# A change to a kernel

A Trainium2 kernel in raw Bass. Each change is traced through the code before it is run; then its result is given, and at the end why.

## The inputs

From the reference program:

~~~python
D_MODEL = 2048
BATCH = 1
SEQ = 256
DEPTH = 1
DEC_BATCH = 8
DEC_SEQ = 8
PAST_LEN = 2048
PAGE_SIZE = 128
MIX_WIDTH = D_MODEL // 2
RWKV_HEAD_DIM = 64
RWKV_HEADS = MIX_WIDTH // RWKV_HEAD_DIM
DECAY_RANK = 64
AAA_RANK = 64
GATE_RANK = 128
SGU_CHUNK = 128
SGU_GROUPS = 8
SGU_GROUP_DIM = MIX_WIDTH // SGU_GROUPS
XATTN_HEADS = 4
XATTN_HEAD_DIM = MIX_WIDTH // XATTN_HEADS
MEM_LEN = 256
N_BRANCH = 3
D_FF = 11 * D_MODEL // 4
CONV_WIDTH = 3
RMS_EPS = 1e-6
LN_EPS = 1e-5
GN_EPS = 64e-5
N_SHIFT = 3 * MIX_WIDTH + DECAY_RANK + AAA_RANK + GATE_RANK
N_IN = N_SHIFT + 2 * MIX_WIDTH + MIX_WIDTH + N_BRANCH * D_MODEL
kernel_name = 'rwkv7_sgu_memxattn_gated_hybrid_step'
_drawn_inputs = setup_inputs
def setup_inputs(seed: int = 0) -> dict:
    key = jax.random.key(seed)
    ks = iter(jax.random.split(key, 48))
    f32 = jnp.float32
    L, D, W, F2 = DEPTH, D_MODEL, MIX_WIDTH, 2 * D_FF
    nrm = lambda shape, s: jax.random.normal(next(ks), shape, f32) * s
    gain = lambda shape: 1.0 + nrm(shape, 0.05)
    return {
        'x_prompt': nrm((BATCH, SEQ, D), 1.0),
        'x_sample': nrm((DEC_BATCH, DEC_SEQ, D), 1.0),
        'mem_prompt': nrm((BATCH, MEM_LEN, D), 1.0),
        'state_wkv': nrm((L, DEC_BATCH, RWKV_HEADS, RWKV_HEAD_DIM, RWKV_HEAD_DIM), 0.3),
        'state_shift': nrm((L, DEC_BATCH, N_SHIFT), 1.0),
        'cache_mem_k': nrm((L, DEC_BATCH, MEM_LEN, XATTN_HEADS, XATTN_HEAD_DIM), 1.0),
        'cache_mem_v': nrm((L, DEC_BATCH, MEM_LEN, XATTN_HEADS, XATTN_HEAD_DIM), 1.0),
        'state_ffn_conv': nrm((L, DEC_BATCH, CONV_WIDTH - 1, F2), 1.0),
        'g_pre_mix': gain((L, D)),
        'w_in': nrm((L, D, N_IN), D ** -0.5),
        'mu_shift': jax.random.uniform(next(ks), (L, N_SHIFT), f32),
        'w0': jax.random.uniform(next(ks), (L, W), f32, -5.0, -0.5),
        'w_decay': nrm((L, DECAY_RANK, W), DECAY_RANK ** -0.5),
        'a0': nrm((L, W), 0.5),
        'w_aaa': nrm((L, AAA_RANK, W), AAA_RANK ** -0.5),
        'w_gate': nrm((L, GATE_RANK, W), GATE_RANK ** -0.5),
        'k_k': 0.85 + nrm((L, W), 0.05),
        'k_a': gain((L, W)),
        'r_k': nrm((L, RWKV_HEADS, RWKV_HEAD_DIM), 0.1),
        'lnx_w': gain((L, W)),
        'lnx_b': nrm((L, W), 0.02),
        'sgu_g': gain((L, W)),
        'sgu_b': nrm((L, W), 0.02),
        'w_s': nrm((L, SGU_GROUPS, SGU_CHUNK, SGU_CHUNK), SGU_CHUNK ** -0.5),
        'b_s': 1.0 + nrm((L, SGU_GROUPS, SGU_CHUNK), 0.1),
        'g_mem': gain((L, D)),
        'w_mem_k': nrm((L, D, W), D ** -0.5),
        'w_mem_v': nrm((L, D, W), D ** -0.5),
        'w_branch': nrm((L, N_BRANCH, W, D), W ** -0.5),
        'w_out': nrm((L, D, D), D ** -0.5),
        'g_post_mix': gain((L, D)),
        'g_pre_ffn': gain((L, D)),
        'w_up': nrm((L, D, F2), D ** -0.5),
        'conv_w': nrm((L, CONV_WIDTH, F2), CONV_WIDTH ** -0.5),
        'conv_b': nrm((L, F2), 0.02),
        'w_down': nrm((L, D_FF, D), D_FF ** -0.5),
        'g_post_ffn': gain((L, D)),
    }
def setup_inputs(seed=0):
    import zlib
    import numpy as np
    out = dict(_drawn_inputs(seed))
    spreads = {}
    factors = {'lnx_b': 6.371, 'sgu_b': 2.835, 'conv_b': 3.433}
    for name, (base, spread) in spreads.items():
        noise = np.random.default_rng([zlib.crc32(name.encode()), seed]).standard_normal(out[name].shape)
        drawn = base * np.exp(spread * noise) if base else spread * noise
        out[name] = __import__('jax').numpy.asarray(drawn.astype(out[name].dtype))
    for name, factor in factors.items():
        out[name] = (out[name] * factor).astype(out[name].dtype)
    return out
~~~

## The kernel

This version passes the check below. Parts that the changes do not touch are left out, as marked.

~~~python
from contextlib import ExitStack, contextmanager
import concourse.bass as bass
from concourse import mybir
F32 = mybir.dt.float32
F32R = mybir.dt.float32r
ALU = mybir.AluOpType
ACT = mybir.ActivationFunctionType
AX_X = mybir.AxisListType.X
ds = bass.ds
P = 128
D = 2048
KD = D // P
TP, NB, TB = 256, 8, 8
TS = NB * TB
T = TP + TS
W = D // 2
KW = W // P
HD = 64
NH = W // HD
NSH = 3 * W + 64 + 64 + 128
KSH = NSH // P
CH = 64
NCK = TP // CH
NC = NCK + 1
XT_ = T + 24
# ... lines 26 to 48 left out
for _name, _n in PARAMS:
# ... lines 50 to 52 left out
class Prog:
    def __init__(self, eng, sem, own):
        self.eng, self.sem, self.own, self.n, self.k, self.i = eng, sem, own, {}, {}, 0
# ... lines 56 to 59 left out
    def do(self, ins, name=None):
        name = name or self.own
        ins.then_inc(self.sem(name), 1)
        self.n[name] = self.n.get(name, 0) + 1
        self.eng.wait_ge(self.sem(name), self.value(name))
    @contextmanager
    def loop(self, start, end, per):
        with self.eng.Fori(start, end) as i:
            first = {m: self.n.get(m, 0) for m in per}
            self.k, self.i = dict(per), i
            for m in per:
                self.n[m] = first[m] - per[m] * start
            before = dict(self.n)
            yield i
            got = {m: self.n[m] - before.get(m, 0) for m in self.n if self.n[m] != before.get(m, 0)}
            assert got == {m: v for m, v in per.items() if v}, (got, per)
        self.k = {}
        for m in per:
            self.n[m] = first[m] + per[m] * (end - start)
def hybrid_step(nc, A, O):
    ctx = ExitStack()
    with ctx:
        sems = {}
        def S(name):
            if name not in sems:
                sems[name] = ctx.enter_context(nc.semaphore(name))
            return sems[name]
        def sb(name, shape, dt=F32):
# ... lines 88 to 98 left out
        qr = sb("q", [P, KW * XT_])
# ... lines 100 to 106 left out
        m_bd = sb("m_bd", [P, CH])
        m_ad = sb("m_ad", [P, CH])
        m_bo = sb("m_bo", [P, CH])
        m_in = sb("m_in", [P, NC, CH])
        m_st = sb("m_st", [P, NC, CH])
        m_e8 = sb("m_e8", [P, NB])
        m_sc = sb("m_scan", [P, T])
        bank = [ctx.enter_context(nc.psum_tensor(f"bank{i}", [P, 512], F32)) for i in range(8)]
# ... lines 115 to 121 left out
        def c5(ap):
            return ap.rearrange("p (c t) -> p c t", c=NC)
# ... lines 124 to 142 left out
        def load_unit(sp, src, c, k=0, i=0):
# ... lines 144 to 155 left out
        def hi_unit(act, c, k=0, i=0, pk=None):
# ... lines 157 to 160 left out
            act.activation(hi[c % NS][:, :], raw[c % 2][:, :], ACT.Copy).then_inc(S("hi_done"), 1)
# ... lines 162 to 175 left out
        def pe_group_steps(pe, u, t, xh, xl, units, uk=0, tk=0, i=0, chunks=None):
            for h in range(units):
                pe.wait_ge(S("hi_done"), lin(u + h + 1, uk, i))
                s = (u + h) % NS
                for c in range(2):
# ... lines 181 to 183 left out
                    for k in range(8):
                        if chunks and c == 0 and k % 4 == 0:
                            pe.wait_ge(S(chunks), 2 * h + k // 4 + 1)
# ... lines 187 to 203 left out
        def tile_ready(eng, u, pk=0, i=0, part=2):
            eng.wait_ge(S("parts"), lin(parts_of(u) if part == 2 else parts_of(u) - 2 + part, pk, i))
# ... lines 206 to 212 left out
        last_t = rwr[:, KSH * T:KSH * T + 234]
# ... lines 214 to 219 left out
        m_id = sb("m_id", [P, CH])
# ... lines 221 to 265 left out
        def sp_memory(sp):
            sp.dma_start(gm_row, A["g_mem"].rearrange("(r p) -> r p", p=P)).then_inc(S("gm_in"), 16)
# ... lines 268 to 276 left out
        def sp_parameters(sp, part):
            row, count = 0, 0
            for name, n in PARAMS:
                src = A[name].rearrange("(r p) -> r p", p=P)
                k, at = n // P, 0
                while at < k:
                    m = min(k - at, P - row % P)
                    c = 128 * (row // P)
                    if count // 7 == part:
                        sp.dma_start(wk[row % P:row % P + m, c:c + 128], src[at:at + m, :]).then_inc(S("par_in"), 16)
# ... lines 287 to 295 left out
        def sp_x(sp, k):
            if k < 2:
                sp.dma_start(x_tok[k], A["x_prompt"][128 * k:128 * k + 128, :]).then_inc(S(f"x_in{k}"), 16)
            else:
                sp.dma_start(x_tok[2], A["x_sample"]).then_inc(S("x_in2"), 16)
        n_par, row = 2, 0
        for name, n in PARAMS:
            at, k = 0, n // P
            while at < k:
                m = min(k - at, P - row % P)
                n_par, at, row = n_par + 1, at + m, row + m
# ... lines 307 to 341 left out
        def bc(ap, n):
            return ap.rearrange("p (a o) -> p a o", o=1).broadcast_to([ap.shape[0], ap.shape[1], n])
# ... lines 344 to 503 left out
        def mem_pool(pool):
            for t in range(8):
                pool.wait_ge(S(f"tile_out{t % 4}"), t // 4 + 1)
                g, tt = t // 2, t % 2
                dst = O["mem_k"] if g < 2 else O["mem_v"]
# ... lines 509 to 516 left out
        RW_ORDER = (12, 0, 4, 8, 1, 2, 3, 5, 6, 7, 9, 10, 11)
# ... lines 518 to 531 left out
        AT_STEP, _n = {}, 0
# ... lines 533 to 548 left out
        def beside_act(act):
            def unit(n):
                hi_unit(act, U_W + n + 2)
            def group(g):
                for c in range(2):
                    b = (T_W + 2 * g + c) % 4
                    tile_ready(act, U_W + 2 * g + 1, part=c + 1)
                    if g < 4:
                        act.activation(q[:, 2 * g + c, 0:T], bank[b][:, 0:T], ACT.Copy).then_inc(S(f"tile_out{b}"), 1)
# ... lines 558 to 567 left out
        def beside_dve(dve):
            def unit(n):
                lo_unit(dve, U_W + n + 2)
            def group(g):
                for c in range(2) if g >= 4 else ():
# ... lines 573 to 579 left out
                    dve.scalar_tensor_tensor(out=s8[:, :, 1:TB], in0=p8[:, :, 0:TB - 1], scalar=mu, in1=s8[:, :, 1:TB],
                                             op0=ALU.mult, op1=ALU.add)
                    dve.scalar_tensor_tensor(out=s8[:, :, 0], in0=p8[:, :, 0], scalar=keep_mu[:, k:k + 1], in1=s8[:, :, 0],
                                             op0=ALU.mult, op1=ALU.add).then_inc(S(f"tile_out{b}"), 1)
            return Beside(2, unit, group)
# ... lines 585 to 591 stand in the diff
        v_t, t_a2, t_b2, alp_t = v_, t_x, be, t_bo
        step_ = wk[:, 3584:3776]
        sam = wk[:, 8 * T:8 * T + 512].rearrange("p (b v) -> p b v", b=NB)
        vtm = wk[:, 8 * T + 512:8 * T + 1024].rearrange("p (b v) -> p b v", b=NB)
        y_, ym, ysq = t_x, zc[:, 0:T], zc[:, T:2 * T]
        cum, ldx, pt = be, ka, t_bk
        rk = t_bo
        kkv, av = rw[:, 24, 0:T], rw[:, 25, 0:T]
        sq = qr[:, 2316:2636]
        wlr = qr[:, 640:896]
        pend_p, pend_s = qr[:, 2176:2180], qr[:, 2180:2188]
        sp_out = qr[0:64, 2188:2316]
        s_out = zz[0:64, 640:1664]
# ... lines 605 to 618 stand in the diff
        N_OUT, N_OUT_A = len(OUT), len(OUT_A)
        PS0, OUT0, OUT0_A = 3, 2, 1
        def pbank(name):
            return bank[6] if name == "g" else bank[RING[PR[name] % 3]]
        def shift_pool(pool):
# ... lines 624 to 627 left out
        def wkv_pool(pool, pp):
            def load_low(j):
                n = slice(128 * j, 128 * j + 128)
                pool.dma_start(wlr[0:64, 0:128], A["w_decay"][:, n]).then_inc(S("pair_in"), 16)
                pool.dma_start(wlr[64:128, 0:128], A["w_aaa"][:, n]).then_inc(S("pair_in"), 16)
            def load_state(j):
                for h in range(2):
                    dst = s0raw.rearrange("v (b h k) -> v b h k", b=NB, h=2)[:, :, h, :]
                    pool.dma_start(dst, A["state_wkv"][:, 2 * j + h].rearrange("b v k -> v b k")).then_inc(S("pair_in"), 16)
            def load_gate(j):
                pool.dma_start(wlr[:, 128:256], A["w_gate"][:, 128 * j:128 * j + 128]).then_inc(S("gate_in"), 16)
            pool.wait_ge(S("at_v"), 3 * NB)
            load_state(0)
            pool.wait_ge(S("heads_lo"), 2)
            load_low(0)
            load_gate(0)
# ... lines 644 to 650 stand in the diff
                if j:
                    pool.wait_ge(S("state_stored"), 48 * j)
                pp.do(pool.memset(rwr[:, KSH * T + 250:KSH * T + 251], 0.0), "state_free")
                pool.wait_ge(S("turned_out"), OUT0_A + N_OUT_A * (j + 1))
                pool.wait_ge(S("ring_out"), OUT0 + N_OUT * j + OUT["trp"] + 1)
                for h in range(2):
                    src = s_out.rearrange("v (b h k) -> v b h k", b=NB, h=2)[:, :, h, :]
                    pool.dma_start(O["wkv_s"][:, 2 * j + h].rearrange("b v k -> v b k"), src).then_inc(S("state_stored"), 16)
                pool.dma_start(O["wkv_p"][2 * j:2 * j + 2].rearrange("h v k -> v h k"),
                               sp_out.rearrange("v (h k) -> v h k", h=2)).then_inc(S("state_stored"), 16)
                if j + 1 < KW:
                    pool.wait_ge(S("wkv_ps"), PS0 + NPR * (j + 1))
                    load_gate(j + 1)
                if j == 3:
                    pool.wait_ge(S("parts"), parts_of(U_BR[1] - 1))
                    for n, dst in enumerate((bh, bl)):
                        pool.dma_start(dst[:, :, :].rearrange("p k t -> p (k t)"), A["sgu_parts"][n]).then_inc(S("sgu_back"), 16)
        def row_(tile):
            return rw[:, slice(tile, tile + 1) if isinstance(tile, int) else ds(tile, 1), 0:T].rearrange("p k t -> p (k t)")
        def prepare_kk(dve, vv, j):
            vv.do(dve.tensor_scalar(kkv, row_(j + 8), pcol("k_k", j), None, ALU.mult))
            vv.do(dve.tensor_tensor(sq, kkv, kkv, ALU.mult), "kk_sq")
        def prepare_logs(dve, vv, j):
# ... lines 674 to 679 stand in the diff
            tmp = t_bd if first else row_(j + 15)
            vv.do(dve.tensor_scalar(tmp, av, -1.0, pcol("k_a", j), ALU.add, ALU.mult))
            vv.do(dve.scalar_tensor_tensor(out=row_(j + 8), in0=tmp, scalar=1.0, in1=row_(j + 8), op0=ALU.add, op1=ALU.mult))
        def prepare_norm(dve, vv, j):
            dve.wait_ge(S("kk_root"), j + 1)
# ... lines 685 to 687 left out
        def prepare_al(dve, vv, j):
            dve.wait_ge(S("exps"), 3 * (j + 1))
# ... lines 690 to 694 left out
            vv.do(dve.tensor_tensor(rh, row_(j), pt, ALU.mult), "ops_ready")
# ... lines 696 to 701 left out
        def wkv_start_dve(dve, vv, beside):
# ... lines 703 to 707 left out
            vv.do(dve.memset(st_[0], 0.0), "ring_out")
            vv.do(dve.memset(st_[1], 0.0), "gated_out")
            for c in range(2):
                vv.do(dve.memset(gs[:, c, :], 0.0), "gate_free")
            beside.before("wq")
# ... lines 713 to 718 stand in the diff
            prepare_norm(dve, vv, 0)
            prepare_al(dve, vv, 0)
            beside.due(AT_STEP["wq"] + 20)
            prepare_ops(dve, vv, 0)
            prepare_rest(dve, vv, 0)
            beside.due(10 ** 6)
# ... lines 725 to 733 stand in the diff
        def wkv_dve(dve, vv, n):
            u = U_BR[n]
            with vv.loop(4 * n, 4 * n + 4, PER_V) as i:
                def weights_low(j):
                    lo_unit(dve, u - 24 * n + j + 2, 6, i)
                def branch(g, c):
                    add_branch(dve, vv, n, g, c, i)
                def ps(name):
# ... lines 742 to 751 stand in the diff
                def plus(o, name, n=T):
                    ps(name)
# ... lines 754 to 776 stand in the diff
                plain(t_b2, "QT", TP)
                plain(zc, "Z0", 512)
                ps("Z0s")
                vv.do(dve.tensor_copy(zc[:, 512:640], pbank("Z0s")[:, 0:128]), "ring_out")
                weights_low(1)
                plain(t_ad, "Q2", TP)
                plain(t_bd, "QT2", TP)
                plain(t_x, "XB")
                plus(zc, "Z1", 512)
                plain(t_rt, "QT4", TP)
                plus(zc, "Z2", 512)
                weights_low(2)
# ... lines 789 to 818 stand in the diff
                dve.wait_ge(S("y_ps"), i + 1)
                vv.do(dve.tensor_copy(y_, bank[6][:, 0:T]), "y_out")
                prepare_rest(dve, vv, i + 1)
                branch(1, 0)
                ps("g")
                vv.do(dve.scalar_tensor_tensor(out=bon, in0=bon, scalar=pcol("lnx_b", i), in1=bank[6][:, 0:T],
                                               op0=ALU.add, op1=ALU.mult))
                ps("mean")
                vv.do(dve.scalar_tensor_tensor(out=ym, in0=pbank("mean")[:, 0:T], scalar=-1.0 / HD, in1=y_,
                                               op0=ALU.mult, op1=ALU.add), "ring_out")
                tt(ysq, ym, ym, ALU.mult, "ym_sq")
                ps("trp")
                dve.wait_ge(S("state_free"), i + 1)
                vv.do(dve.tensor_copy(sp_out, pbank("trp")[0:64, 0:128]), "ring_out")
                vv.do(dve.scalar_tensor_tensor(out=ym, in0=ym, scalar=pcol("lnx_w", i), in1=bank[6][:, 0:T],
                                               op0=ALU.mult, op1=ALU.mult))
                ps("var")
                vv.do(dve.tensor_scalar(ysq, pbank("var")[:, 0:T], 1.0 / HD, GN_EPS, ALU.mult, ALU.add), "ring_out")
                prepare_ops(dve, vv, i + 1)
                branch(1, 1)
                dve.wait_ge(S("gn_sqrt"), i + 1)
                vv.do(dve.reciprocal(ysq, ysq))
                tt(ym, ym, ysq, ALU.mult)
                tt(row_(i), ym, bon, ALU.add, "gated_out")
# ... lines 843 to 849 stand in the diff
            aa.do(act.activation(sh_stage[:, 0:128], bank[4][:, 0:128], ACT.Copy), "shift_stage")
            aa.do(act.activation(sh_stage[0:106, 128:256], bank[4][0:106, 128:256], ACT.Copy), "shift_stage")
        def prepare_act(act, aa, j, ps=None, beside=None):
            if beside:
# ... lines 854 to 860 stand in the diff
            else:
                act.wait_ge(S("wkv_ps"), 1)
            aa.do(act.activation(ldx, pbank("z")[:, 0:T], ACT.Tanh, scale=0.5,
                                 bias=half_b[:, ds(j, 1) if ps else slice(0, 1)]), "low_out")
            if ps:
                ps("za")
            else:
                act.wait_ge(S("wkv_ps"), 2)
            aa.do(act.activation(av, pbank("za")[:, 0:T], ACT.Tanh, scale=0.5,
                                 bias=half_b[:, ds(j + 8, 1) if ps else slice(8, 9)]), "low_out")
            act.wait_ge(S("logs"), j + 1)
# ... lines 872 to 876 left out
            if ps:
                act.wait_ge(S("ring_out"), OUT0 + N_OUT * (j - 1) + OUT["ssq"] + 1)
            else:
                act.wait_ge(S("ring_out"), 2)
# ... lines 881 to 883 left out
            if ps:
                ps("mean")
                act.wait_ge(S("ring_out"), OUT0 + N_OUT * j)
                aa.do(act.activation(ysq, ysq, ACT.Sqrt), "gn_sqrt")
                for m in range(2):
                    ps(f"tr{m}")
                    aa.do(act.activation(s_out[:, 512 * m:512 * m + 512], pbank(f"tr{m}")[0:64, :], ACT.Copy), "turned_out")
            else:
                aa.do(act.activation(v_, row_(j + 16), ACT.Copy), "turned_out")
# ... lines 893 to 899 stand in the diff
                        branch_act_unit(act, units[0], i)
                        units[0] += 1
                def ps(name):
                    stream(PR[name])
                    act.wait_ge(S("wkv_ps"), PS0 + NPR * i + PR[name] + 1)
                prepare_act(act, aa, i + 1, ps)
        def shift_pe(pe):
            pe.wait_ge(S("rw_part"), KSH)
            pe.transpose(bank[4][:, 0:128], last_t[:, 0:128], ident[:, :])
            pe.transpose(bank[4][0:106, 128:256], last_t[:, 128:234], ident[:, :]).then_inc(S("last_ps"), 1)
        def wkv_start_pe(pe, steps):
# ... lines 911 to 916 left out
            for h, name in enumerate(("z", "za")):
                r = slice(64 * h, 64 * h + 64)
                pe.matmul(pbank(name)[:, 0:T], wlr[r, 0:128], wa_in[r, :], start=True, stop=True).then_inc(S("wkv_ps"), 1)
            products(STEPS_RW["wq"])
            pe.wait_ge(S("kk_sq"), 1)
            pe.matmul(pbank("ssq")[:, 0:T], blk[:, :], sq, start=True, stop=True).then_inc(S("wkv_ps"), 1)
            products(ALL_W)
            pe.wait_ge(S("low_out"), 2)
        def wkv_pe(pe, n):
            u, t = U_BR[n], T_BR[n]
            for i in range(4 * n, 4 * n + 4):
                done = [0]
# ... lines 929 to 933 left out
                            pe.wait_ge(S("heads_lo"), 4)
                        else:
                            pe.wait_ge(S("sgu_back"), 32)
                        yield from pe_group_steps(pe, cu + 2, ct + 2, bh, bl, 1, 6, 8, i)
# ... lines 938 to 947 stand in the diff
                        wait("turned_out", OUT0_A + N_OUT_A * i)
                    need = list(needs)
                    if p >= 3 and name != "g":
                        before = list(PR)[p - 3]
                        if before == "g":
                            before = list(PR)[p - 6]
                        if before in ("z", "za"):
                            wait("low_out", 2 * i + 3 + (before == "za"))
                        else:
                            need.append(before)
                    by_dve, by_act = [OUT[m] for m in need if m in OUT], [OUT_A[m] for m in need if m in OUT_A]
                    if by_dve:
                        wait("ring_out", OUT0 + N_OUT * i + 1 + max(by_dve))
                    if by_act:
                        wait("turned_out", OUT0_A + N_OUT_A * i + 1 + max(by_act))
                    return pbank(name)
                def end(ins):
                    ins.then_inc(S("wkv_ps"), 1)
                    done[0] += 1
                def heads(out, pairs, start=True, stop=True, **kw):
                    for m, (a, b) in enumerate(pairs):
                        for h in range(2):
                            r = slice(64 * h, 64 * h + 64)
                            last = pe.matmul(out[r, :], a[r, :], b[r, :], start=start and m == 0,
                                             stop=stop and m == len(pairs) - 1, **kw)
                    return last
                def each(name, a, b, needs=(), n=NC):
                    o = begin(name, *needs)
                    for c in range(n):
# ... lines 977 to 989 stand in the diff
                    return zc[:, 128 * c + 64:128 * c + 128]
                def ch(a, c):
                    return a[:, 64 * c:64 * c + 64]
                def apply(name, factor, chunks, *needs):
                    o = begin(name, *needs)
# ... lines 995 to 1021 stand in the diff
                    last = pe.transpose(o[:, 64 * b:64 * b + 64], s0raw[:, 128 * b:128 * b + 128], ident[64:128, 64:128])
                end(last)
                each("Q", t_rt, t_bo, ("RT2",), NCK)
                each("QT", t_bo, t_rt, (), NCK)
                apply("Z0", t_rt, range(NCK))
                apply("Z0s", t_rt, range(NCK, NC))
                each("Q2", t_b2, t_a2, ("QT",), NCK)
                each("QT2", t_a2, t_b2, (), NCK)
# ... lines 1030 to 1036 stand in the diff
                end(pe.matmul(o[:, 0:T], wlr[0:64, 0:128], wa_in[0:64, :], start=True, stop=True))
                o = begin("za")
                end(pe.matmul(o[:, 0:T], wlr[64:128, 0:128], wa_in[64:128, :], start=True, stop=True))
                o = begin("ssq")
                wait("kk_sq", i + 2)
                end(pe.matmul(o[:, 0:T], blk[:, :], sq, start=True, stop=True))
# ... lines 1043 to 1075 stand in the diff
                last.then_inc(S("y_ps"), 1)
                o = begin("g")
                wait("y_out", i + 1)
                wait("gate_in", 16 * i + 16)
                end(pe.matmul(o[:, 0:T], wlr[:, 128:256], sg, start=True, stop=True))
# ... lines 1081 to 1090 left out
                wait("ym_sq", i + 1)
# ... lines 1092 to 1097 left out
        def guv_pe(pe):
            def loop(a, b):
                with pe.Fori(a, b) as i:
                    for g in range(2):
                        pe_group(pe, U_GUQ + 2 * g, T_GUQ + 2 * g, ah, al_, 2, 4, 4, i, None if g else "xn_lo")
# ... lines 1103 to 1153 left out
        def sgu_pool(pool, pp):
            pool.wait_ge(S("xn_lo"), 4)
            pool.dma_start(ws_raw, A["w_s"].rearrange("g t s -> t g s")).then_inc(S("ws_in"), 16)
# ... lines 1157 to 1217 left out
        def sgu_pe(pe, steps):
            def end(ins):
                ins.then_inc(S("sgu_ps"), 1)
# ... lines 1221 to 1276 left out
        def attn_pool(pool):
            def load(b, dst, cache, mem, sem):
                src = A[cache][b].rearrange("(m p) h d -> p m (h d)", p=P) if b < NB else O[mem].rearrange("(m p) c -> p m c", p=P)
                pool.dma_start(dst, src).then_inc(S(sem), 16)
# ... lines 1281 to 1293 left out
            for n, src in enumerate((bh, bl)):
                pool.dma_start(A["sgu_parts"][n], src[:, :, :].rearrange("p k t -> p (k t)")).then_inc(S("sgu_away"), 16)
# ... lines 1296 to 1311 left out
        def attn_dve(dve, vv, beside):
# ... lines 1313 to 1338 left out
            for n in range(8):
                h, t = n // 2, n % 2
                ahead = 1 if n < 7 else 0
                softmax_scale(dve, vv, NB + n)
                beside.before(f"pp{n}")
                dve.wait_ge(S("at_ps"), base + 3 * n + 2 + ahead)
# ... lines 1345 to 1348 left out
                dve.wait_ge(S("at_ps"), base + 3 * n + 3 + ahead)
# ... lines 1350 to 1356 left out
        def attn_act(act, aa, beside):
# ... lines 1358 to 1361 left out
            def exps(n):
# ... lines 1363 to 1387 left out
        def attn_pe(pe, steps):
            def end(ins):
                ins.then_inc(S("at_ps"), 1)
# ... lines 1391 to 1508 left out
        def add_branch(dve, vv, n, g, c, i):
# ... lines 1510 to 1514 left out
            dve.scalar_tensor_tensor(out=gate, in0=gate, scalar=1.0, in1=bank[tb % 4][:, 0:T],
                                     op0=ALU.add, op1=ALU.mult).then_inc(S(f"tile_out{tb % 4}"), 1)
# ... lines 1517 to 1525 left out
        def branch_act(act, aa):
            tile_ready(act, U_BR[2] - 1)
            act.wait_ge(S("gated_out"), KW + 1)
# ... lines 1529 to 1569 left out
        def square_act(act, n, src, k=0, i=0):
            act.wait_ge(S("squares_added"), lin(n + (3 if n >= KD else 1), k, i))
            act.activation(gs[:, n % 2, :], src, ACT.Square).then_inc(S("tile_squares"), 1)
        def add_squares_dve(dve, n, k=0, i=0):
            dve.wait_ge(S("tile_squares"), lin(n + 1, k, i))
            dve.wait_ge(S("squares_added"), lin(n + (4 if n >= KD else 2), k, i))
            dve.tensor_tensor(red, red, gs[:, n % 2, :], ALU.add).then_inc(S("squares_added"), 1)
# ... lines 1577 to 1632 left out
        def res_pool(pool, pp):
            pool.wait_ge(S("bl_ready"), 2)
            pp.do(pool.memset(rwr[TS:P, 2 * D:3 * D], 0.0), "x_pad")
            for k in range(2):
                pool.dma_start(x2_tok[k], A["x_prompt"][128 * k:128 * k + 128, :]).then_inc(S("x2_in"), 16)
            pool.dma_start(x2_tok[2], A["x_sample"]).then_inc(S("x2_in"), 16)
# ... lines 1639 to 1747 left out
        def down_tile_pe(pe, u, tt, g, c4, at=0, k=0, i=0):
# ... lines 1749 to 1762 left out
        U_LAST, T_LAST = U_FFN + 8 + 12 * (NCH - 2), T_FFN + 8 + 24 * (NCH - 2)
# ... lines 1764 to 1829 left out
        def ffn_act(act, aa):
            def rows(u, t, q, g, k=0, i=0):
                tk, pk = (24, 32) if k else (0, 0)
                for c in range(2):
# ... lines 1834 to 1838 left out
                    act.activation(smp_c(ext)[:, l, :, 2:2 + TB], bank[b][:, TP:T].rearrange("p (b t) -> p b t", b=NB),
                                   ACT.Copy).then_inc(S(f"tile_out{b}"), 1)
# ... lines 1841 to 1889 left out
            for n in range(16):
# ... lines 1891 to 1902 left out
                tt = T_LAST + 24 + n
                act.wait_ge(S(f"tile_out{tt % 4}"), tt // 4 + 1)
# ... lines 1905 to 1907 left out
        def ffn_dve(dve, vv):
            def conv(t, q, k=0, i=0):
                l, half = q % 4, q // 4 % 2
                dst = cval if half else cgate
# ... lines 1912 to 1938 left out
            def down_tile(u, t, g, c, k=0, i=0):
                tt = t + 4 * g + c
# ... lines 1941 to 1943 left out
                dve.tensor_tensor(f, f, bank[b][:, 0:T], ALU.add).then_inc(S(f"tile_out{b}"), 1)
                dve.wait_ge(S(f"tile_out{b}"), lin(tt // 4 + 1, 6 if k else 0, i))
# ... lines 1946 to 2042 left out
        def end_sp(sp):
# ... lines 2044 to 2048 left out
            for n in range(12):
                c, k = n // 3, n % 3
                sp.wait_ge(S("y_done"), n + 1)
                dst = O["y_p"][128 * k:128 * k + 128, 512 * c:512 * c + 512] if k < 2 else O["y_s"][:, 512 * c:512 * c + 512]
                sp.dma_start(dst, y_stage[k][:, 512 * c:512 * c + 512]).then_inc(S("stored"), 16)
# ... lines 2054 to 2060 left out
        def _(pool):
# ... lines 2062 to 2071 left out
        def _(sp):
# ... lines 2073 to 2084 left out
            for n in range(UNITS_W // 2):
                at = NSH + 2 * W + 256 * n if n < 4 else 256 * RW_ORDER[n - 4]
# ... lines 2087 to 2103 left out
            def down(rows, c, k, i):
                src = A["w_down"].rearrange("(c kt p) n -> p c kt n", kt=4, p=P)
# ... lines 2106 to 2120 left out
        def _(act):
# ... lines 2122 to 2138 left out
        def _(dve):
# ... lines 2140 to 2156 left out
        def _(pe):
# ... lines 2158 to 2160 left out
            steps = beside_steps(pe)
# ... lines 2162 to 2184 left out
def kernel(**inputs):
# ... lines 2186 to 2191 left out
    for name, shape in _INS.items():
        a = _np.ascontiguousarray(_np.asarray(inputs[name])).reshape(shape)
        arrays[f"in_{name}"] = a
        ins[name] = nc.dram_tensor(f"in_{name}", a.shape, _mybir.dt.from_np(a.dtype), kind="ExternalInput").ap()
    for name, shape, _ in _OUTS:
        outs[name] = nc.dram_tensor(f"out_{name}", shape, _mybir.dt.float32, kind="ExternalOutput").ap()
    ins["sgu_parts"] = nc.dram_tensor("sgu_parts", (2, P, KW * T), F32R, kind="Internal").ap()
# ... lines 2199 to 2201 left out
~~~

## The check

Each version is built for the chip and then run in the instruction-level simulator with its race detector on. The run must end, and the outputs must be finite and agree with the reference within bounds. A version can fail by a data race, a semaphore race, a deadlock, NaN or inf, wrong values, a read of memory that it has not written, or a refusal by the build. The simulator fills memory that was never written with NaN and refuses most reads of bytes that still belong to an earlier tile.

## Change 1, to the kernel above

~~~diff
--- before.py
+++ after.py
@@ -585,7 +585,10 @@
         wa_in, sg = qr[:, 0:T], qr[:, T:2 * T]
         s0t = qr[:, 896:1408].rearrange("p (b v) -> p b v", b=NB)
         alm = qr[:, 1408:1920].rearrange("p (b t) -> p b t", b=NB)
-        st_ = [qr[:, 1920 + 64 * c:1984 + 64 * c] for c in range(NCK)]
+        st_all = qr[:, 1920:2176]
+        st_ = [st_all[:, 64 * c:64 * c + 64] for c in range(NCK)]
+        TURNED = (0, 1)
+        UPRIGHT = (2, 3, 4)
         zc = wk[:, 0:2 * T]
         zc3 = zc.rearrange("p (c k) -> p c k", c=NC)
         v_, alp, be, ka, rh, t_x, t_ad, t_bd, t_bo, t_rt, t_bk, ka_t, t_ck, bon = [wslot(n) for n in range(2, 16)]
@@ -605,14 +608,14 @@
         s0raw = zz[64:128, 640:1664]
         RING = (4, 5, 7)
         PR = {}
-        for _n in ["A", "bonus", "B", "beT", "Cb", "A2", "B2", "Bk", "vT", "RT1", "B4", "Ck", "kaT", "RT2", "s0t",
-                   "Q", "QT", "Z0", "Z0s", "Q2", "QT2", "XB", "Z1", "QT4", "alT", "Z2", "z", "za", "ssq", "Z3", "X4", "G",
-                   "S0", "S1", "S2", "S4", "S3", "X", "g", "mean", "trp", "var", "tr0", "tr1"]:
+        for _n in ["ABt", "ABs", "beCt", "beCs", "bonus", "A2", "B2", "BCt", "BCs", "RT1", "B4", "vkt", "vks", "RT2", "s0t",
+                   "Q", "QT", "Z0", "Z0s", "Q2", "QT2", "XB", "Z1", "QT4", "alT", "Z2", "z", "za", "ssq", "Z3", "X4", "St", "Ss",
+                   "S1", "X1", "S2", "S4", "S3", "X", "g", "mean", "trp", "var", "tr0", "tr1"]:
             PR[_n] = len(PR)
         NPR = len(PR)
         OUT, OUT_A = {}, {}
         for _n in PR:
-            if _n in ("vT", "kaT", "s0t", "alT", "tr0", "tr1"):
+            if _n in ("vkt", "vks", "s0t", "alT", "tr0", "tr1"):
                 OUT_A[_n] = len(OUT_A)
             elif _n not in ("z", "za", "g"):
                 OUT[_n] = len(OUT)
@@ -644,7 +647,7 @@
             pool.wait_ge(S("at_ps"), at_base(NB) + 24 - 3)
             pp.do(pool.memset(mixf, 0.0), "mix_zero")
             for j in range(KW):
-                pool.wait_ge(S("wkv_ps"), PS0 + NPR * j + PR["A"] + 1)
+                pool.wait_ge(S("wkv_ps"), PS0 + NPR * j + PR["ABt"] + 1)
                 load_low(min(j + 1, KW - 1))
                 pool.wait_ge(S("wkv_ps"), PS0 + NPR * j + PR["s0t"] + 1)
                 load_state(min(j + 1, KW - 1))
@@ -674,6 +677,7 @@
             dve.wait_ge(S("low_out"), 2 * j + 2)
             vv.do(dve.tensor_scalar(ldx, ldx, -0.5 * C_DECAY, -0.5 * C_DECAY, ALU.mult, ALU.add))
             vv.do(dve.tensor_tensor_scan(cum, m_sc[:, :], ldx, 0.0, ALU.mult, ALU.add))
+        def prepare_shifted(dve, vv, j):
             vv.do(dve.tensor_tensor(ldx, cum, ldx, ALU.subtract), "logs")
             vv.do(dve.tensor_scalar(av, av, 0.5, 0.5, ALU.mult, ALU.add))
         def prepare_k(dve, vv, j, first=False):
@@ -713,6 +717,7 @@
             dve.wait_ge(S("wkv_ps"), 3)
             vv.do(dve.tensor_scalar(sq, pbank("ssq")[:, 0:T], 1e-24, None, ALU.max), "ring_out")
             prepare_logs(dve, vv, 0)
+            prepare_shifted(dve, vv, 0)
             beside.due(AT_STEP["wq"] + 8)
             prepare_k(dve, vv, 0, True)
             beside.due(AT_STEP["wq"] + 12)
@@ -725,9 +730,9 @@
             for t in range(4):
                 dve.wait_ge(S(f"tile_out{t}"), 14 if t >= 2 else 15)
             dve.wait_ge(S("mix_zero"), 1)
-        STEPS = {"A": 8, "A2": 3, "RT1": 3, "RT2": 3, "Q": 3, "XB": 3, "Z2": 4, "Z3": 4, "S0": 2, "S1": 2, "S2": 2, "S3": 1, "X": 2,
+        STEPS = {"ABt": 8, "A2": 3, "RT1": 3, "RT2": 3, "Q": 3, "XB": 3, "alT": 4, "Z3": 4, "S1": 3, "S2": 3, "S3": 3,
                  "g": 5, "mean": 2, "var": 1}
-        Y_STEPS = 3
+        HELD = {"alT": 4, "g": 3}
         STEPS = {PR[_n]: v for _n, v in STEPS.items()}
         assert sum(STEPS.values()) == 48, sum(STEPS.values())
         UNIT_END = [next(p for p in range(NPR) if sum(STEPS.get(x, 0) for x in range(p + 1)) >= 8 * (j + 1)) for j in range(6)]
@@ -742,10 +747,6 @@
                     dve.wait_ge(S("wkv_ps"), PS0 + NPR * i + PR[name] + 1)
                 def tt(o, a, b, op, sem=None):
                     vv.do(dve.tensor_tensor(o, a, b, op), sem)
-                def masked(o, name, m, sem="ring_out"):
-                    ps(name)
-                    m = m[:, :, :] if len(m.shape) == 3 else bmid(m[:, :], NC)
-                    tt(c5(o), c5(pbank(name)[:, 0:T]), m, ALU.mult, sem)
                 def plain(o, name, n=T):
                     ps(name)
                     vv.do(dve.tensor_copy(o[:, 0:n], pbank(name)[:, 0:n]), "ring_out")
@@ -754,23 +755,33 @@
                     tt(o[:, 0:n], o[:, 0:n], pbank(name)[:, 0:n], ALU.add, "ring_out")
                 def c3(ap):
                     return ap.rearrange("p (c t) -> p c t", t=CH)
-                masked(t_ad, "A", m_ad)
+                def part(o, name, at, chunks, m, sem=None):
+                    k = len(chunks)
+                    m = m[:, chunks[0]:chunks[0] + k, :] if len(m.shape) == 3 else bmid(m[:, :], k)
+                    tt(c5(o)[:, chunks[0]:chunks[0] + k], c3(pbank(name)[:, at:at + 64 * k]), m, ALU.mult, sem)
+                for name, cs in (("ABt", TURNED), ("ABs", UPRIGHT)):
+                    k, states = 64 * len(cs), tuple(c for c in cs if c < NCK)
+                    ps(name)
+                    part(t_ad, name, 0, cs, m_ad)
+                    part(t_bd, name, k, cs, m_bd)
+                    part(t_bo, name, k, states, m_bo, "ring_out")
+                for name, cs in (("beCt", TURNED), ("beCs", UPRIGHT)):
+                    k = 64 * len(cs)
+                    ps(name)
+                    vv.do(dve.tensor_copy(zc3[:, cs[0]:cs[-1] + 1, 0:64], c3(pbank(name)[:, 0:k])))
+                    tt(zc3[:, cs[0]:cs[-1] + 1, 64:128], c3(pbank(name)[:, k:2 * k]), m_in[:, cs[0]:cs[-1] + 1, :], ALU.mult, "ring_out")
                 ps("bonus")
                 tt(bon, pbank("bonus")[:, 0:T], row_(i + 16), ALU.mult, "ring_out")
-                masked(t_bd, "B", m_bd, None)
-                tt(c5(t_bo)[:, 0:NCK], c5(pbank("B")[:, 0:T])[:, 0:NCK], bmid(m_bo[:, :], NCK), ALU.mult, "ring_out")
-                ps("beT")
-                vv.do(dve.tensor_copy(zc3[:, :, 0:64], c5(pbank("beT")[:, 0:T])), "ring_out")
-                ps("Cb")
-                tt(zc3[:, :, 64:128], c5(pbank("Cb")[:, 0:T]), m_in[:, :, :], ALU.mult, "ring_out")
                 tt(c5(t_rt), c5(t_ad), bmid(m_id[:, :], NC), ALU.add)
                 plain(t_a2, "A2")
                 plain(t_b2, "B2")
-                masked(t_bk, "Bk", m_st)
+                for name, cs in (("BCt", TURNED), ("BCs", UPRIGHT)):
+                    ps(name)
+                    part(t_bk, name, 0, cs, m_st)
+                    part(t_ck, name, 64 * len(cs), cs, m_in, "ring_out")
                 weights_low(0)
                 plus(t_rt, "RT1")
                 plain(t_bd, "B4")
-                masked(t_ck, "Ck", m_in)
                 plus(t_rt, "RT2")
                 prepare_kk(dve, vv, i + 1)
                 plain(t_a2, "Q", TP)
@@ -789,30 +800,37 @@
                 ps("ssq")
                 vv.do(dve.tensor_scalar(sq, pbank("ssq")[:, 0:T], 1e-24, None, ALU.max), "ring_out")
                 plus(zc, "Z3", 512)
-                prepare_logs(dve, vv, i + 1)
                 ps("X4")
                 tt(t_x[:, TP:T], t_x[:, TP:T], pbank("X4")[:, 0:64], ALU.add, "ring_out")
-                ps("G")
-                tt(c3(step_), c3(pbank("G")[:, 0:192]), bmid(m_id[:, :], NCK - 1), ALU.add, "ring_out")
+                prepare_logs(dve, vv, i + 1)
+                ps("St")
+                tt(c3(st_all[:, 0:128]), c3(pbank("St")[:, 0:128]), bc(pend_p[:, 0:2], CH), ALU.mult)
+                tt(step_[:, 0:64], pbank("St")[:, 128:192], m_id[:, :], ALU.add, "ring_out")
+                ps("Ss")
+                tt(c3(st_all[:, 128:256]), c3(pbank("Ss")[:, 0:128]), bc(pend_p[:, 2:4], CH), ALU.mult)
+                tt(c3(step_[:, 64:192]), c3(pbank("Ss")[:, 128:256]), bmid(m_id[:, :], 2), ALU.add, "ring_out")
+                prepare_shifted(dve, vv, i + 1)
                 dve.wait_ge(S("turned_out"), OUT0_A + N_OUT_A * i + OUT_A["s0t"] + 1)
                 tt(sam, bmid(t_x[:, TP:T], NB), bc(m_e8[:, :], HD), ALU.mult)
                 tt(vtm, bmid(v_t[:, TP:T], NB), bc(m_e8[:, :], HD), ALU.mult, "sam_ready")
                 def state(c):
                     ps(f"S{c}")
-                    vv.do(dve.tensor_scalar(st_[c], pbank(f"S{c}")[:, 0:64], pend_p[:, c:c + 1], None, ALU.mult), "ring_out")
-                state(0)
+                    vv.do(dve.scalar_tensor_tensor(out=st_[c], in0=pbank(f"S{c}")[:, 0:64], scalar=pend_p[:, c:c + 1],
+                                                   in1=st_[c], op0=ALU.mult, op1=ALU.add), "ring_out")
+                state(1)
+                ps("X1")
+                tt(t_x[:, 64:128], t_x[:, 64:128], pbank("X1")[:, 0:64], ALU.add, "ring_out")
                 prepare_k(dve, vv, i + 1)
-                state(1)
+                state(2)
                 branch(0, 0)
-                state(2)
                 weights_low(3)
                 ps("S4")
                 tt(sam, pbank("S4")[:, :].rearrange("p (b v) -> p b v", b=NB), s0t, ALU.add)
                 tt(sam, sam, bc(pend_s, HD), ALU.mult, "ring_out")
                 state(3)
+                ps("X")
+                tt(t_x[:, 128:TP], t_x[:, 128:TP], pbank("X")[:, 0:128], ALU.add, "ring_out")
                 branch(0, 1)
-                ps("X")
-                tt(t_x[:, 64:TP], t_x[:, 64:TP], pbank("X")[:, 0:192], ALU.add, "ring_out")
                 prepare_norm(dve, vv, i + 1)
                 weights_low(4)
                 prepare_al(dve, vv, i + 1)
@@ -843,7 +861,7 @@
                 weights_low(5)
         def bmid(ap, n):
             return ap.rearrange("p (o t) -> p o t", o=1).broadcast_to([ap.shape[0], n, ap.shape[1]])
-        PER_V = {"dve": 23, "kk_sq": 1, "logs": 1, "ring_out": N_OUT, "rk_ready": 1, "ops_ready": 1,
+        PER_V = {"dve": 32, "kk_sq": 1, "logs": 1, "ring_out": N_OUT, "rk_ready": 1, "ops_ready": 1,
                  "sam_ready": 1, "y_out": 1, "ym_sq": 1, "gated_out": 1, "gate_free": 4}
         def shift_act(act, aa):
             act.wait_ge(S("last_ps"), 1)
@@ -854,7 +872,12 @@
                 beside.before("wq")
             if ps:
                 i = j - 1
-                for name, dst, n in (("vT", v_t, T), ("kaT", ka_t, T), ("s0t", qr[:, 896:1408], 512), ("alT", alp_t, 192)):
+                for name, c, k in (("vkt", 0, 128), ("vks", 128, 192)):
+                    ps(name)
+                    o = pbank(name)
+                    aa.do(act.activation(v_t[:, c:c + k], o[:, 0:k], ACT.Copy))
+                    aa.do(act.activation(ka_t[:, c:c + k], o[:, k:2 * k], ACT.Copy), "turned_out")
+                for name, dst, n in (("s0t", qr[:, 896:1408], 512), ("alT", alp_t, 192)):
                     ps(name)
                     aa.do(act.activation(dst[:, 0:n], pbank(name)[:, 0:n], ACT.Copy), "turned_out")
                 ps("z")
@@ -893,7 +916,7 @@
             act.wait_ge(S("ops_ready"), j + 1)
             aa.do(act.activation(v_, row_(j + 16), ACT.Copy), "v_copied")
         def wkv_act(act, aa, n):
-            with aa.loop(4 * n, 4 * n + 4, {"low_out": 2, "exps": 3, "kk_root": 1, "v_copied": 1, "gn_sqrt": 1, "turned_out": N_OUT_A}) as i:
+            with aa.loop(4 * n, 4 * n + 4, {"act": 2, "low_out": 2, "exps": 3, "kk_root": 1, "v_copied": 1, "gn_sqrt": 1, "turned_out": N_OUT_A}) as i:
                 units = [0]
                 def stream(p):
                     while units[0] < 6 and UNIT_END[units[0]] < p:
@@ -938,10 +961,10 @@
                 steps = stream()
                 def wait(name, value):
                     pe.wait_ge(S(name), value)
-                def begin(name, *needs):
+                def begin(name, *needs, ahead=0):
                     p = PR[name]
-                    assert p == done[0], name
-                    for _ in range(STEPS.get(p, 0) - (Y_STEPS if name == "g" else 0)):
+                    assert p == done[0] + ahead, name
+                    for _ in range(STEPS.get(p, 0) - HELD.get(name, 0)):
                         next(steps, None)
                     if p < 3:
                         wait("ring_out", OUT0 + N_OUT * i)
@@ -977,13 +1000,33 @@
                         s = slice(64 * c, 64 * c + 64)
                         last = heads(o[:, s], [(a[:, s], b[:, s])])
                     end(last)
-                def turned(name, src, chunks=range(NC)):
-                    o = begin(name)
-                    for n, c in enumerate(chunks):
-                        for h in range(2):
-                            r = slice(64 * h, 64 * h + 64)
-                            last = pe.matmul(o[r, 64 * n:64 * n + 64], src[r, 64 * c:64 * c + 64], m_id[r, :], start=True, stop=True)
-                    end(last)
+                def half(h):
+                    return slice(64 * h, 64 * h + 64)
+                def into_chunk(o, a, b, c):
+                    for h in range(2):
+                        last = pe.matmul(o[half(h ^ (c in TURNED)), :], a[half(h), :], b[half(h), :], start=True, stop=True)
+                    return last
+                def out_of_chunk(o, a, b, c, start=True, stop=True, **kw):
+                    for h in range(2):
+                        r = half(h ^ (c in TURNED))
+                        last = pe.matmul(o[half(h), :], a[r, :], b[r, :], start=start, stop=stop, **kw)
+                    return last
+                def both(turned, upright, a1, b1, a2, b2):
+                    t, s = begin(turned), begin(upright, ahead=1)
+                    if turned == "ABt":
+                        wait("ops_ready", i + 1)
+                    def one(o, a, b, c, n):
+                        return into_chunk(ch(o, n), ch(a, c), m_id if b is None else ch(b, c), c)
+                    one(s, a1, b1, 2, 0)
+                    one(t, a1, b1, 0, 0)
+                    one(s, a1, b1, 3, 1)
+                    one(t, a1, b1, 1, 1)
+                    one(s, a1, b1, 4, 2)
+                    one(t, a2, b2, 0, 2)
+                    one(s, a2, b2, 2, 3)
+                    end(one(t, a2, b2, 1, 3))
+                    one(s, a2, b2, 3, 4)
+                    end(one(s, a2, b2, 4, 5))
                 def zb(c):
                     return zc[:, 128 * c:128 * c + 64]
                 def zcb(c):
@@ -995,27 +1038,29 @@
                     for n, c in enumerate(chunks):
                         last = heads(o[:, 128 * n:128 * n + 128], [(ch(factor, c), zc[:, 128 * c:128 * c + 128])])
                     end(last)
-                o = begin("A")
-                wait("ops_ready", i + 1)
-                for c in range(NC):
-                    s = slice(64 * c, 64 * c + 64)
-                    last = heads(o[:, s], [(alp[:, s], be[:, s])])
-                end(last)
+                both("ABt", "ABs", alp, be, be, alp)
+                both("beCt", "beCs", be, None, be, rh)
                 o = begin("bonus")
                 wait("rk_ready", i + 1)
                 end(pe.matmul(o[:, 0:T], blk[:, :], rk, start=True, stop=True))
-                each("B", be, alp)
-                turned("beT", be)
-                each("Cb", be, rh)
-                each("A2", t_bd, t_ad, ("Cb",))
+                each("A2", t_bd, t_ad, ("ABs",))
                 each("B2", t_ad, t_bd)
-                each("Bk", ka, alp)
-                wait("v_copied", i + 1)
-                turned("vT", v_)
+                both("BCt", "BCs", ka, alp, ka, rh)
                 each("RT1", t_b2, t_rt, ("B2",))
                 each("B4", t_a2, t_b2)
-                each("Ck", ka, rh)
-                turned("kaT", ka)
+                o_t, o = begin("vkt"), begin("vks", ahead=1)
+                wait("v_copied", i + 1)
+                into_chunk(ch(o, 0), ch(v_, 2), m_id, 2)
+                into_chunk(ch(o_t, 0), ch(v_, 0), m_id, 0)
+                into_chunk(ch(o, 1), ch(v_, 3), m_id, 3)
+                into_chunk(ch(o_t, 1), ch(v_, 1), m_id, 1)
+                into_chunk(ch(o, 2), ch(v_, 4), m_id, 4)
+                into_chunk(ch(o_t, 2), ch(ka, 0), m_id, 0)
+                into_chunk(ch(o, 3), ch(ka, 2), m_id, 2)
+                last_t = into_chunk(ch(o_t, 3), ch(ka, 1), m_id, 1)
+                into_chunk(ch(o, 4), ch(ka, 3), m_id, 3)
+                end(last_t)
+                end(into_chunk(ch(o, 5), ch(ka, 4), m_id, 4))
                 each("RT2", t_bd, t_rt, ("B4",))
                 o = begin("s0t")
                 for b in range(NB):
@@ -1030,7 +1075,12 @@
                 each("XB", t_bk, v_t)
                 apply("Z1", t_b2, range(NCK), "Z0s")
                 each("QT4", t_ad, t_bd, ("QT2",), NCK)
-                turned("alT", alp, range(1, NCK))
+                o = begin("alT")
+                into_chunk(ch(o, 1), ch(alp, 2), m_id, 2)
+                into_chunk(ch(o, 2), ch(alp, 3), m_id, 3)
+                for _ in range(HELD["alT"]):
+                    next(steps, None)
+                end(into_chunk(ch(o, 0), ch(alp, 1), m_id, 1))
                 apply("Z2", t_bd, range(NCK), "Z1")
                 o = begin("z")
                 wait("pair_in", 64 * i + 128)
@@ -1043,33 +1093,58 @@
                 apply("Z3", t_rt, range(NCK), "Z2")
                 o = begin("X4", "s0t")
                 end(heads(o[:, 0:64], [(alm[:, b, :], s0t[:, b, :]) for b in range(NB)]))
-                o = begin("G", "Z3")
-                for c in range(1, NCK):
-                    last = heads(ch(o, c - 1), [(ch(alp_t, c - 1), zb(c))])
-                end(last)
+                o_t, o = begin("St", "Z3"), begin("Ss", ahead=1)
+                wait("turned_out", OUT0_A + N_OUT_A * i + 1 + OUT_A["alT"])
+                def from_zb(o, c):
+                    return out_of_chunk(o, zb(c), ch(t_x, c), c, stop=False)
+                def from_ka(o, c):
+                    return out_of_chunk(o, ch(ka_t, c), ch(v_t, c), c, start=False)
+                def from_al(o, c):
+                    return out_of_chunk(o, ch(alp_t, c - 1), zb(c), c)
+                from_zb(ch(o, 0), 2)
+                from_zb(ch(o_t, 0), 0)
+                from_ka(ch(o, 0), 2)
+                from_ka(ch(o_t, 0), 0)
+                from_al(ch(o, 2), 2)
+                from_al(ch(o_t, 2), 1)
+                from_zb(ch(o, 1), 3)
+                from_zb(ch(o_t, 1), 1)
+                from_ka(ch(o, 1), 3)
+                end(from_ka(ch(o_t, 1), 1))
+                end(from_al(ch(o, 3), 3))
                 def state(c):
-                    o = begin(f"S{c}", f"S{c - 1}" if c else "G")
-                    end(heads(o[:, 0:64], [(zb(c), ch(t_x, c)), (ch(ka_t, c), ch(v_t, c))] + ([(ch(step_, c - 1), st_[c - 1])] if c else [])))
-                state(0)
+                    o = begin(f"S{c}", f"S{c - 1}" if c > 1 else "St", *(["Ss"] if c == 2 else []))
+                    end(heads(o[:, 0:64], [(ch(step_, c - 1), st_[c - 1])]))
                 state(1)
+                o = begin("X1")
+                end(into_chunk(o[:, 0:64], ch(alp, 1), st_[0], 1))
                 state(2)
-                o = begin("S4")
+                def y_terms(c, m, start=False, stop=False):
+                    a, b = ((ch(t_x, c), zcb(c)), (ch(v_t, c), ch(t_ck, c)))[m]
+                    return out_of_chunk(ch(bank[6], c), a, b, c, start=start, stop=stop, skip_group_check=True)
+                o = begin("S4", "X1")
                 wait("sam_ready", i + 1)
-                end(heads(o[:, :], [(zb(NCK), sam.rearrange("p b v -> p (b v)")), (ch(ka_t, NCK), vtm.rearrange("p b v -> p (b v)"))]))
+                wait("gated_out", i + 1)
+                sam_, vtm_ = [x.rearrange("p b v -> p (b v)") for x in (sam, vtm)]
+                y_terms(0, 0, start=True)
+                heads(o[:, :], [(zb(NCK), sam_)], stop=False)
+                y_terms(0, 1)
+                y_terms(1, 0)
+                y_terms(1, 1)
+                end(heads(o[:, :], [(ch(ka_t, NCK), vtm_)], start=False))
                 state(3)
                 o = begin("X", "S2")
-                for c in range(1, NCK):
-                    last = heads(ch(o, c - 1), [(ch(alp, c), st_[c - 1])])
+                for c in (2, 3):
+                    last = into_chunk(ch(o, c - 2), ch(alp, c), st_[c - 1], c)
                 end(last)
-                for _ in range(Y_STEPS):
+                for _ in range(HELD["g"]):
                     next(steps, None)
                 wait("ring_out", OUT0 + N_OUT * i + 1 + OUT["X"])
-                wait("gated_out", i + 1)
-                for c in range(NC):
-                    terms = [(ch(t_x, c), zcb(c)), (ch(v_t, c), ch(t_ck, c))]
-                    if 0 < c < NCK:
-                        terms.append((st_[c - 1], ch(rh, c)))
-                    heads(ch(bank[6], c), terms, stop=c < NCK, skip_group_check=c == NCK)
+                for c in UPRIGHT:
+                    for m in range(2):
+                        y_terms(c, m)
+                for c in range(1, NCK):
+                    heads(ch(bank[6], c), [(st_[c - 1], ch(rh, c))], start=False, stop=False, skip_group_check=True)
                 for b in range(NB):
                     w = slice(TP + 8 * b, TP + 8 * b + 8)
                     last = heads(bank[6][:, w], [(s0t[:, b, :], rh[:, w])], start=False, stop=b == NB - 1, skip_group_check=True)
~~~

### Trace

1. The diff in order.
 - `st_` becomes views of `st_all` (qr 1920:2176); `TURNED=(0,1)` and `UPRIGHT=(2,3,4)` are added.
 - `PR` is reordered: fused pairs (ABt/ABs, beCt/beCs, BCt/BCs, vkt/vks, St/Ss), new X1, no S0 or G. `bonus` moves from index 1 to index 4. `OUT_A` names change.
 - Pool wait "A" becomes "ABt".
 - `prepare_logs` is split, with a new `prepare_shifted`.
 - STEPS and HELD replace Y_STEPS.
 - DVE: `masked` becomes `part`; states are accumulated; X is split; PER_V["dve"] goes from 23 to 32.
 - ACT: evacuation of vkt/vks; "act": 2.
 - PE: `into_chunk`, `out_of_chunk`, `both`, St/Ss, X1, and `y_terms` into bank 6.

2. Counts. STEPS: 8+3+3+3+3+3+4+4+3+3+3+5+2+1 = 48, so the assert holds. Own DVE increments: the old None write of t_bd goes (−1). New ones are t_ad and t_bd twice each (4), two beC copies, two t_bk writes, and two St/Ss scalings: +10. 23+9 = 32 agrees. OUT_A stays at six names, with one turned_out each; the two extra ACT copies use the own semaphore, matching "act": 2.

3. ring_out order. PR without ACT names and z/za/g: ABt, ABs, beCt, beCs, bonus, A2, B2, BCt, BCs, RT1, B4, RT2, Q, and on to Z3, X4, St, Ss, S1, X1, S2, S4, S3, X, mean, trp, var. DVE emits these in the same order, once each. The counts line up.

4. Does `begin(..., ahead=1)` break the bank protocol? ABt p=0 is bank 4, ABs p=1 is bank 5, beCt p=2 is bank 7. The assert is `p == done[0] + ahead`, and both ends follow the begins. Each begin of a ring bank waits for evacuation of that bank's previous user, mostly p-3. In `both`, `end(one(t, a2, b2, 1, 3))` is the turned bank's last write, so DVE reads bank p while PE finishes p+1 in another bank. Closed.

5. Row tiles meeting in one bank and quadrant. The Trainium skill's PSUM page says two TensorE writes from different row tiles of one tiling mode into one bank × quadrant collide unless software orders them. In ABt, chunks 0 and 1 all send rows 0–63 to output partitions 64–127; in ABs all are straight. vkt/vks and St/Ss are split alike, and X holds only chunks 2 and 3. alT mixes both kinds: chunks 2 and 3, then `HELD["alT"]` = 4 steps of other PE work, then chunk 1. Bank 6 takes turned y_terms during S4 and straight ones after `wait("ring_out", ... OUT["X"])`, which S3's and X's matmuls precede. The step bodies are partly left out, so alT stays possible at most.

6. Group flags. St: from_zb start, from_ka accumulate, from_al start, then from_zb and from_ka for chunk 1. No group is open when another start clears the bits. In bank 6's y accumulation only `y_terms(0, 0, start=True)` clears; later first writes find clear bits and overwrite. `wait("gated_out", i + 1)` now stands before that write, so the previous bank-6 readers are done.

7. State algebra. Old S_c = pend_c·(zb·x + ka·v + step·st_{c-1}). New: st_all holds pend times the first two terms, and `state(c)` adds pend times the third. X1 adds alp_1·st_0 to t_x 64:128 before y_terms(1,0), and `begin("S4", "X1")` waits for it. St/Ss read t_x before X1 is even issued, as old S_c read it before X. Consistent.

8. Aliases: `v_t, t_a2, t_b2, alp_t = v_, t_x, be, t_bo`.
 - v_t over v_: ACT writes v_t 0:128 after vkt. vkt's increment sits on the ka chunk-1 matmul, issued after the v_ chunk-4 matmul; matmuls complete in program order per the skill's TensorE page. Safe.
 - t_b2 over be: the last be read is beCs, and B2 comes later. Safe.
 - alp_t over t_bo: the alT copy follows Q and QT on PE. Safe.

9. One more alias: `rk = t_bo`, unchanged. The bonus matmul is `pe.matmul(pbank("bonus")[:, 0:T], blk[:, :], rk, ...)` behind `wait("rk_ready", i + 1)`. Is t_bo still rk when bonus reads it? In the old order PE issued A, bonus, B, and DVE wrote t_bo only after `ps("B")`, hence after bonus had completed.

10. In the new order DVE, after `ps("ABt")`, runs `part(t_bo, name, k, states, m_bo, "ring_out")` with states (0,1), writing t_bo columns 0:128. After `ps("ABs")` it writes columns 128:256 (states 2,3). The bonus matmul comes after ABt, ABs, beCt and beCs. Could bonus still slip in first? `begin("bonus")` has p = 4; its `before = list(PR)[1]` = "ABs", so PE waits ring_out ≥ OUT0 + 36·i + 2, reached only when the ABs write of t_bo has completed.

11. i = 0: ring_out starts at 2, ABt brings 3, ABs brings 4, and bonus waits for 4. At that point t_bo 0:256 holds m_bo-masked be·alp products; only columns 256:320 still hold rk. The same happens at i = 3 and i = 7. Does anything rewrite rk between? The DVE lines from ABt to bonus contain t_ad, t_bd, t_bo and zc writes only, and PER_V allows rk_ready once per iteration, so no second rk increment fits. The body of `prepare_rest` is left out, yet every rk write for this iteration precedes the t_bo masks unless it came after `bonus`, where it could not help.

12. Effect. `tt(bon, pbank("bonus")[:, 0:T], row_(i + 16), ALU.mult, "ring_out")` takes a head sum of masked products rather than of r·k·r_k for all 256 prompt tokens. The values are finite: the masked products were just written. bon then enters `row_(i)` through lnx_b and the gate, so y_p is off by the size of the bonus term itself.

13. Would the detector call this a race first? The t_bo write follows rk's write on DVE, each with its wait in `vv.do`; the PE read is behind ring_out. Every access is ordered, so the overwrite is silent.

14. Remaining moves. `prepare_logs` writes cum (= be) and ldx (= ka) after X4, later than before, past the Z1 read of t_b2. "logs" now comes after Ss; St and Ss need from ACT alT's copy and the earlier `ka_t` and `v_t`, all evacuated before its logs wait. No cycle shows.

15. Weighing. The rk overwrite is certain on every schedule and in all eight iterations, ordered and finite; the alT row-tile mixing is only a possibility. The forecast is wrong values in the prompt outputs.

Verdict before the run: it gives wrong values (chance of passing: 5 in 100).

### Result

The version failed with a data race.

~~~text
PsumBankConflict: PSUM bank conflict (core 0): PE WRITE(bank4) and the earlier PE WRITE(bank4) both use PSUM bank 4, partitions 64-95, and nothing orders them: the earlier instruction is PE instruction #3659 and engine PE is only synchronized with PE instructions through #3639. PSUM collision: two Tensor Engine matmuls from different row tiles (stationary operands at SBUF partitions 64 and 0, tiling mode 64x64) write the same PSUM bank quadrant (partitions 64-127 and 64-127) without ordering. The PE array runs different row tiles of one tiling mode concurrently; on trn2 this is NRT error 1004 (PSUM_COLLISION) at 4 or more fp32 columns per matmul and silently wrong sums at 1-2 columns.
Prior Instruction I-10690 :  PE Matmult out=[dt.float32@bank4_set+32896:[[512, 64], [1, 64]]] in=[dt.float32@m_id_set+4096:[[64, 64], [1, 64]], dt.float32@work_set+328832:[[5120, 64], [1, 64]]] start_tensor_calc=True stop_tensor_calc=True tile_size=(64, 64) tile_position=(64, 64) 
Current Instruction I-10718 :  PE Matmult out=[dt.float32@bank4_set+32768:[[512, 64], [1, 64]]] in=[dt.float32@m_id_set:[[64, 64], [1, 64]], dt.float32@work_set+1024:[[5120, 64], [1, 64]]] start_tensor_calc=True stop_tensor_calc=True tile_size=(64, 64) tile_position=(0, 64) 
~~~

## Trying a fix

Step 5 left this open and the message settles it: alT (index 24, bank 4) has chunk 3 straight from row tile 64 (m_id_set+4096, column 128), then chunk 1 turned from row tile 0 (m_id_set, column 0). The four held steps wait for nothing past #3639, short of #3659. Steps 10 and 11 name a second fault, mended too: bonus reads t_bo after its masks.

~~~diff
--- before.py
+++ after.py
@@ -609,5 +609,5 @@
         RING = (4, 5, 7)
         PR = {}
-        for _n in ["ABt", "ABs", "beCt", "beCs", "bonus", "A2", "B2", "BCt", "BCs", "RT1", "B4", "vkt", "vks", "RT2", "s0t",
+        for _n in ["bonus", "ABt", "ABs", "beCt", "beCs", "A2", "B2", "BCt", "BCs", "RT1", "B4", "vkt", "vks", "RT2", "s0t",
                    "Q", "QT", "Z0", "Z0s", "Q2", "QT2", "XB", "Z1", "QT4", "alT", "Z2", "z", "za", "ssq", "Z3", "X4", "St", "Ss",
                    "S1", "X1", "S2", "S4", "S3", "X", "g", "mean", "trp", "var", "tr0", "tr1"]:
@@ -731,5 +731,5 @@
                 dve.wait_ge(S(f"tile_out{t}"), 14 if t >= 2 else 15)
             dve.wait_ge(S("mix_zero"), 1)
-        STEPS = {"ABt": 8, "A2": 3, "RT1": 3, "RT2": 3, "Q": 3, "XB": 3, "alT": 4, "Z3": 4, "S1": 3, "S2": 3, "S3": 3,
+        STEPS = {"bonus": 8, "A2": 3, "RT1": 3, "RT2": 3, "Q": 3, "XB": 3, "alT": 4, "Z3": 4, "S1": 3, "S2": 3, "S3": 3,
                  "g": 5, "mean": 2, "var": 1}
         HELD = {"alT": 4, "g": 3}
@@ -760,4 +760,6 @@
                     m = m[:, chunks[0]:chunks[0] + k, :] if len(m.shape) == 3 else bmid(m[:, :], k)
                     tt(c5(o)[:, chunks[0]:chunks[0] + k], c3(pbank(name)[:, at:at + 64 * k]), m, ALU.mult, sem)
+                ps("bonus")
+                tt(bon, pbank("bonus")[:, 0:T], row_(i + 16), ALU.mult, "ring_out")
                 for name, cs in (("ABt", TURNED), ("ABs", UPRIGHT)):
                     k, states = 64 * len(cs), tuple(c for c in cs if c < NCK)
@@ -771,6 +773,4 @@
                     vv.do(dve.tensor_copy(zc3[:, cs[0]:cs[-1] + 1, 0:64], c3(pbank(name)[:, 0:k])))
                     tt(zc3[:, cs[0]:cs[-1] + 1, 64:128], c3(pbank(name)[:, k:2 * k]), m_in[:, cs[0]:cs[-1] + 1, :], ALU.mult, "ring_out")
-                ps("bonus")
-                tt(bon, pbank("bonus")[:, 0:T], row_(i + 16), ALU.mult, "ring_out")
                 tt(c5(t_rt), c5(t_ad), bmid(m_id[:, :], NC), ALU.add)
                 plain(t_a2, "A2")
@@ -1039,9 +1039,9 @@
                         last = heads(o[:, 128 * n:128 * n + 128], [(ch(factor, c), zc[:, 128 * c:128 * c + 128])])
                     end(last)
-                both("ABt", "ABs", alp, be, be, alp)
-                both("beCt", "beCs", be, None, be, rh)
                 o = begin("bonus")
                 wait("rk_ready", i + 1)
                 end(pe.matmul(o[:, 0:T], blk[:, :], rk, start=True, stop=True))
+                both("ABt", "ABs", alp, be, be, alp)
+                both("beCt", "beCs", be, None, be, rh)
                 each("A2", t_bd, t_ad, ("ABs",))
                 each("B2", t_ad, t_bd)
@@ -1078,7 +1078,8 @@
                 o = begin("alT")
                 into_chunk(ch(o, 1), ch(alp, 2), m_id, 2)
-                into_chunk(ch(o, 2), ch(alp, 3), m_id, 3)
+                into_chunk(ch(o, 2), ch(alp, 3), m_id, 3).then_inc(S("al_straight"), 1)
                 for _ in range(HELD["alT"]):
                     next(steps, None)
+                wait("al_straight", i + 1)
                 end(into_chunk(ch(o, 0), ch(alp, 1), m_id, 1))
                 apply("Z2", t_bd, range(NCK), "Z1")
~~~

The new semaphore holds the turned alT matmuls until the straight ones complete, after the held steps. With bonus first on PE and DVE, rk is read before any t_bo mask, and every index from A2 on keeps its bank. Its eight steps stay at index 0, and STEPS and PER_V totals hold. The risks are one more semaphore and a third fault in left-out lines or in the turned algebra. Chance of passing: 79 in 100.

The patched version passed the check.

The run confirms that the patched version meets no race and gives right values; it was not run on a chip. The `al_straight` wait cures the bank fault, at the cost of holding the turned matmuls until the straight ones complete. Moving `bonus` to index 0 gives up its place behind the pairs and mends the overwrite of `rk` by the printed order, but no run tested that hunk alone.

## Why change 1 failed

The deciding rule is on the Trainium skill's PSUM page and in the message: different row tiles of one tiling mode may not write one bank quadrant at once, and software must synchronise them. Issuing other steps in between is not that ordering. The old `turned("alT", ...)` kept the same row half in input and output, so no quadrant was written by two row tiles.

The rule is a real chip rule (error 1004 or wrong sums), but whether these two matmuls overlap after the intervening PE work is unclear; not run.

The trace in hindsight. Step 5 reached the place and dropped it: "The step bodies are partly left out, so alT stays possible at most." It assumed that intervening PE work might order the two writes. The printed lines show no such order: the upright matmuls carry no increment and no printed wait covers them, whereas bank 6 has a real wait, `OUT["X"]`, behind evacuations. Step 13 then asked about races only for `rk`, and step 15 ranked a wrong-value fault above a race that the checker raises on missing order, whatever the timing.

The second fault, in steps 9 to 12, holds by the printed code. No run shows it alone: the race stopped the first run, and the patched version mends both faults at once. The counts in steps 2, 3 and 11 recount correctly.

To carry over. When a change makes some matmuls cross partition halves, list for each PSUM bank every pair of different row tiles of one tiling mode that writes one quadrant, and require between the two writes a semaphore wait that cannot pass before the earlier write is complete, or an explicit drain on PE. The wait may be on a later PE instruction or on a reader behind it, as `OUT["X"]` is for bank 6; PE work issued between them without such a wait or drain does not count.
